# A change to a kernel

A Trainium2 kernel in Tile. Each change is traced through the code before it is run; then its result is given, and at the end why.

## The inputs

From the reference program:

~~~python
D_MODEL = 1024
BATCH = 1
SEQ = 256
DEPTH = 2
F32 = jnp.float32
MEM_LEN = 256
HEAD_DIM = 64
BLOCK = 128
SWA_HEADS = 8
SWA_KV_HEADS = 2
WINDOW = 128
S5_WIDTH = 512
S5_GROUP = 16
S5_GROUPS = S5_WIDTH // S5_GROUP
S5_STATE = 64
CONV_WIDTH = 512
CONV_K = 31
DIFF_HEADS = 4
DIFF_V_DIM = 2 * HEAD_DIM
CROSS_HEADS = 4
CROSS_HEAD_DIM = 128
CROSS_WIDTH = CROSS_HEADS * CROSS_HEAD_DIM
FFN_DIM = 2816
N_BRANCHES = 4
A_Q = SWA_HEADS * HEAD_DIM
A_KV = SWA_KV_HEADS * HEAD_DIM
D_QK = DIFF_HEADS * 2 * HEAD_DIM
D_V = DIFF_HEADS * DIFF_V_DIM
CONV_IN = 2 * CONV_WIDTH
GATE_COLS = N_BRANCHES * D_MODEL
MIX_IN = A_Q + 2 * A_KV + 2 * D_QK + D_V + S5_WIDTH + CONV_IN + GATE_COLS
MIX_SPLITS = (A_Q, A_Q + A_KV, A_Q + 2 * A_KV, A_Q + 2 * A_KV + D_QK, A_Q + 2 * A_KV + 2 * D_QK, A_Q + 2 * A_KV + 2 * D_QK + D_V, A_Q + 2 * A_KV + 2 * D_QK + D_V + S5_WIDTH, A_Q + 2 * A_KV + 2 * D_QK + D_V + S5_WIDTH + CONV_IN)
DEEPNORM_ALPHA = (2.0 * DEPTH) ** 0.25
~~~

The reference program's inputs, by name, type and shape:

~~~text
x: float32 [1, 256, 1024]
mem: float32 [1, 256, 1024]
ffn1_w_in: float32 [2, 1024, 5632]
ffn1_w_out: float32 [2, 2816, 1024]
ffn1_ln_g: float32 [2, 1024]
ffn1_ln_b: float32 [2, 1024]
mix_w_in: float32 [2, 1024, 7936]
swa_sinks: float32 [2, 8]
swa_proj: float32 [2, 512, 1024]
s5_a_re: float32 [2, 32, 64]
s5_a_im: float32 [2, 32, 64]
s5_log_step: float32 [2, 32]
s5_b_re: float32 [2, 32, 64, 16]
s5_b_im: float32 [2, 32, 64, 16]
s5_c_re: float32 [2, 32, 16, 64]
s5_c_im: float32 [2, 32, 16, 64]
s5_d: float32 [2, 512]
s5_glu_w: float32 [2, 512, 512]
s5_glu_b: float32 [2, 512]
s5_proj: float32 [2, 512, 1024]
conv_w: float32 [2, 31, 512]
conv_b: float32 [2, 512]
conv_ln_g: float32 [2, 512]
conv_ln_b: float32 [2, 512]
conv_proj: float32 [2, 512, 1024]
diff_lq1: float32 [2, 64]
diff_lk1: float32 [2, 64]
diff_lq2: float32 [2, 64]
diff_lk2: float32 [2, 64]
diff_norm_g: float32 [2, 128]
diff_proj: float32 [2, 512, 1024]
mix_w_out: float32 [2, 1024, 1024]
mix_ln_g: float32 [2, 1024]
mix_ln_b: float32 [2, 1024]
mem_ln_g: float32 [1024]
mem_ln_b: float32 [1024]
cross_wq: float32 [2, 1024, 512]
cross_wkv: float32 [2, 1024, 1024]
cross_wo: float32 [2, 512, 1024]
cross_ln_g: float32 [2, 1024]
cross_ln_b: float32 [2, 1024]
ffn2_w_in: float32 [2, 1024, 5632]
ffn2_w_out: float32 [2, 2816, 1024]
ffn2_ln_g: float32 [2, 1024]
ffn2_ln_b: float32 [2, 1024]
~~~

## The kernel

This version passes the check below. Parts that the changes do not touch are left out, as marked.

~~~python
import math
from contextlib import ExitStack
import concourse.bass as bass
import concourse.tile as tile
from concourse import mybir
from concourse._compat import with_exitstack
F32 = mybir.dt.float32
F32R = mybir.dt.float32r
I32 = mybir.dt.int32
BF16 = mybir.dt.bfloat16
AF = mybir.ActivationFunctionType
ALU = mybir.AluOpType
AX = mybir.AxisListType
P = 128
D = 1024
SEQ = 256
DEPTH = 2
FFN = 2816
ALPHA = (2.0 * DEPTH) ** 0.25
EPS = 1e-5
NEG = -1e30
GELU_C = math.sqrt(2.0 / math.pi)
C_AQ, C_AK, C_DQ, C_DK, C_DV, C_SU, C_CU, C_GL = 0, 512, 768, 1280, 1792, 2304, 2816, 3840
NRAW = 3
CAP_FFN = 10
CAP_MIX = 6
CAP_MIX_END = 14
N4 = 35
N2 = 12
POOL_CONV = (3,)
SLIP = 0.0
FILL = 5.0
class Half:
    def __init__(self, hi, lo, n):
        self.h = hi.rearrange("p (k n) -> p k n", n=n)
        self.l = lo.rearrange("p (k n) -> p k n", n=n)
class Weights:
    def __init__(self, nc, V, S, raw_pool, new_tile, units):
        self.V, self.S = V, S
        self.nc, self.raw_pool, self.new_tile, self.units = nc, raw_pool, new_tile, units
        self.n_dma = self.n_split = self.n_taken = self.n_freed = 0
        self.raw, self.ready = {}, {}
        self.cap = CAP_FFN
        self.hold = False
    def _dma(self, parts=1):
        u = self.n_dma
        key, ap, k, n = self.units[u]
        t = self.raw_pool.tile([P, 2048], F32, tag="raw", name="raw")
# ... lines 49 to 58 left out
        self.raw[u] = t
        self.n_dma += 1
    def _split(self):
        i = self.n_split
        u, h = divmod(i, 2)
        while self.n_dma <= u:
            self._dma()
        src = self.raw[u][:, h * 1024:(h + 1) * 1024]
        hi, lo = self.new_tile(F32R), self.new_tile(F32R)
        self.S.copy(out=hi, in_=src)
        self.V.tensor_tensor(out=lo, in0=src, in1=hi.bitcast(F32), op=ALU.subtract)
        self.ready[i] = Half(hi, lo, self.units[u][3])
        self.n_split += 1
    def pump(self, n=1):
        while n > 0 and not self.hold and self.n_split < 2 * len(self.units) and self.n_split - self.n_freed < self.cap:
            self._split()
            n -= 1
        while self.n_dma < len(self.units) and 2 * (self.n_dma - NRAW + 1) <= self.n_split:
            self._dma()
    def take(self, key):
        i = self.n_taken
        if i >= self.n_split:
            self._split()
        self.pump()
        assert self.units[i // 2][0] == key, (self.units[i // 2][0], key)
        self.n_taken += 1
        return self.ready.pop(i)
    def free(self, n=1):
        self.n_freed += n
        self.pump()
class Pace:
    COST = {"pe": (0.0, 0.00042), "dve": (0.07, 0.00104), "act": (0.03, 0.00093), "pool": (0.1, 0.0022)}
    AHEAD = 6.0
    def __init__(self):
        self.t = dict.fromkeys(self.COST, 0.0)
        self.ready = {}
        self.last = 0.0
    def wrap(self, eng, name):
        return Paced(self, eng, name)
    def issue(self, name, op, out, ins):
        n = math.prod(out.shape[1:])
        if name == "pe":
            n *= 2 if op == "transpose" else 4 if ins[0].dtype == F32 else 1
        start = max(self.t[name], self.t["pe"] - self.AHEAD)
        for x in ins:
            for k in self.parts(x):
                e, t = self.ready.get(k, (name, 0.0))
                if e != "pe" or name != "pe":
                    start = max(start, t + (0.12 if e == name else 0.2))
        c0, c1 = self.COST[name]
        end = self.t[name] = start + c0 + c1 * n
        for k in self.parts(out):
            self.ready[k] = name, end
        self.last = max(self.last, end)
    def parts(self, x):
        size = 1 + sum((n - 1) * abs(st) for st, n in list(x.ap)[1:])
        o = x.offset % max(1, list(x.ap)[0][0])
        return [(x.tensor.name, i) for i in range(o // 128, (o + size - 1) // 128 + 1)]
class Paced:
    def __init__(self, pace, eng, name):
        self.pace, self.eng, self.name = pace, eng, name
    def __getattr__(self, op):
        f = getattr(self.eng, op)
        def emit(*a, **k):
            aps = [x for x in list(a) + [v for n, v in k.items() if n not in ("out", "accum_out")] if hasattr(x, "tensor")]
            out = k["out"] if "out" in k else aps.pop(0)
            if "dma" not in op:
                self.pace.issue(self.name, op, out, aps)
            return f(*a, **k)
        return emit
@with_exitstack
def hybrid_decoder_kernel(ctx: ExitStack, tc: tile.TileContext, io, dbg=None, depth=DEPTH):
    nc = tc.nc
    V, S, G, T = nc.vector, nc.scalar, nc.gpsimd, nc.tensor
    out = io["out"]
    if dbg and "_pe" in dbg:
        T = dbg["_pe"](T)
    pace = Pace()
    est = pace.t
    T, V, S, G = (pace.wrap(e, n) for e, n in ((T, "pe"), (V, "dve"), (S, "act"), (G, "pool")))
    def mark(name):
        if dbg and "_mark" in dbg:
            dbg["_mark"](name)
    const = ctx.enter_context(tc.tile_pool(name="const", bufs=1))
    raw_pool = ctx.enter_context(tc.tile_pool(name="raw", bufs=NRAW))
    p4 = ctx.enter_context(tc.tile_pool(name="p4", bufs=N4))
    p2 = ctx.enter_context(tc.tile_pool(name="p2", bufs=N2))
    small = ctx.enter_context(tc.tile_pool(name="small", bufs=24))
    psum = ctx.enter_context(tc.tile_pool(name="psum", bufs=8, space=bass.MemoryType.PSUM))
    dram = ctx.enter_context(tc.tile_pool(name="dram", bufs=1, space=bass.MemoryType.DRAM))
    ctx.enter_context(tc.manual_schedule())
    def ps():
        return psum.tile([P, 512], F32, tag="b", name="b")
    def t4(dt=F32):
        return p4.tile([P, 1024], dt, tag="s4", name="s4")
    def t2(dt=F32):
        return p2.tile([P, 512], dt, tag="s2", name="s2")
    def sm(n=16):
        return small.tile([P, 32], F32, tag="sm", name="sm")[:, 0:n]
    def dump(name, ap):
        if dbg is not None and name in dbg:
            nc.sync.dma_start(out=dbg[name], in_=ap)
    def mm3(o, lh, ll, rh, rl, start, stop, skip=False):
        T.matmul(o, lh, rh, start=start, stop=False, skip_group_check=skip)
        T.matmul(o, lh, rl, start=False, stop=False, skip_group_check=skip)
        T.matmul(o, ll, rh, start=False, stop=stop, skip_group_check=skip)
    def mm(o, lhsT, rhs, start=True, stop=True, skip=False):
        T.matmul(o, lhsT, rhs, start=start, stop=stop, skip_group_check=skip)
    def tt(eng, o, a, b, op):
        eng.tensor_tensor(out=o, in0=a, in1=b, op=op)
    def stt(o, a, s, b, op0, op1):
        V.scalar_tensor_tensor(out=o, in0=a, scalar=s, in1=b, op0=op0, op1=op1)
    def ts(eng, o, a, s1, s2, op0, op1):
        eng.tensor_scalar(out=o, in0=a, scalar1=s1, scalar2=s2, op0=op0, op1=op1)
    def w_cols(key, ap, c0):
        rows = ap.shape[0]
        return [(key, ap[r:r + 512, c0:c0 + 512].rearrange("(k p) n -> p k n", p=P), 4, 512) for r in range(0, rows, 512)]
    def w_256(key, ap, c0):
        return [(key, ap[:, c0:c0 + 256].rearrange("(k p) n -> p k n", p=P), 8, 256)]
    def w_rows(key, ap, r0):
        return [(key, ap[r0:r0 + 256, :].rearrange("(k p) n -> p k n", p=P), 2, 1024)]
    def ffn_units(w_in, w_out):
        u = w_cols("gate0", w_in, 0) + w_cols("up0", w_in, FFN)
        u += w_256("gate", w_in, 512) + w_256("up", w_in, FFN + 512)
        u += w_rows("out", w_out, 0) + w_rows("out", w_out, 256)
        for s in range(3, 11):
            u += w_256("gate", w_in, s * 256) + w_256("up", w_in, FFN + s * 256)
            if s < 9:
                u += w_rows("out", w_out, (s - 1) * 256)
        for s in range(8, 11):
            u += w_rows("out", w_out, s * 256)
        return u
    MIX_ORDER = (3, 0, "swa_proj", 1, "glu", "diff_proj", "s5_proj", 2, "conv_proj")
# ... lines 192 to 214 left out
    W = Weights(nc, V, S, raw_pool, t4, units)
# ... lines 216 to 224 left out
    ident = const.tile([P, P], F32, name="ident")
    G.iota(iota[:, 0:P], pattern=[[1, P]], base=0, channel_multiplier=-1, allow_small_or_imprecise_dtypes=True)
    G.tensor_scalar(out=ident, in0=iota[:, 0:P], scalar1=0.0, scalar2=1.0, op0=ALU.is_equal, op1=ALU.mult)
    mhalf = const.tile([P, 8], F32, name="mhalf")
    G.memset(mhalf, -0.5)
    def bcast_rows(dst, row):
        nc.sync.dma_start(out=dst, in_=row.partition_broadcast(P))
    def transpose_blocks(src, nb):
        b = ps()
        for i in range(nb):
            T.transpose(b[:, i * P:(i + 1) * P], src[:, i * P:(i + 1) * P], ident)
        return b
    def split_psum(b, hi, lo, scale=None):
        if scale is None:
            S.copy(out=hi, in_=b)
            tt(V, lo, b, hi.bitcast(F32), ALU.subtract)
        else:
            S.activation(out=hi, in_=b, func=AF.Copy if isinstance(scale, float) else AF.Identity, scale=scale)
            stt(lo, b, scale, hi.bitcast(F32), ALU.mult, ALU.subtract)
    def new_T():
        return [[t4(F32R), t4(F32R)], [t4(F32R), t4(F32R)]]
    def emit_T(xc, xT, c):
        for h in range(2):
            b = transpose_blocks(xc[:, h * 512:(h + 1) * 512], 4)
            hi, lo = (xT[s][h].rearrange("p (k t) -> p k t", t=SEQ)[:, :, c * P:(c + 1) * P] for s in range(2))
            split_psum(b.rearrange("p (k t) -> p k t", t=P), hi, lo)
    def xs(xT, s, kc, c=None):
        t = xT[s][kc // 4][:, (kc % 4) * SEQ:(kc % 4 + 1) * SEQ]
        return t if c is None else t[:, c * P:(c + 1) * P]
    def rstd(r, var, eps):
        n = r.shape[1]
        V.tensor_scalar(out=r, in0=var, scalar1=eps, scalar2=None, op0=ALU.add)
        tt(G, r, r, mhalf[:, 0:n], ALU.pow)
    class Norm:
        def __init__(self, z, g, b, eps):
            self.z, self.g, self.b, self.eps = z, g, b, eps
            self.st, self.mv, self.r = sm(12), sm(2), sm(1)
        def half(self, h, bank=None, f=None):
            s = slice(h * 512, (h + 1) * 512)
            if bank is not None:
                stt(self.z[:, s], bank, f, self.z[:, s], ALU.mult, ALU.add)
            V.bn_stats(out=self.st[:, h * 6:(h + 1) * 6], in_=self.z[:, s])
        def scale(self):
            V.bn_aggr(out=self.mv, in_=self.st)
            V.tensor_scalar(out=self.r, in0=self.mv[:, 1:2], scalar1=self.eps, scalar2=None, op0=ALU.add)
            tt(G, self.r, self.r, mhalf[:, 0:1], ALU.pow)
        def apply(self, h):
            s = slice(h * 512, (h + 1) * 512)
            stt(self.z[:, s], self.z[:, s], self.mv[:, 0:1], self.g[:, s], ALU.subtract, ALU.mult)
            stt(self.z[:, s], self.z[:, s], self.r, self.b[:, s], ALU.mult, ALU.add)
        def finish(self, pump):
            self.scale()
            if pump:
                W.pump()
            self.apply(0)
            self.apply(1)
    def block_norm(xc, g, b):
        return Norm(xc, g, b, EPS / (ALPHA * ALPHA))
    def load_ln(g_row, b_row):
        g, b = t4(), t4()
        bcast_rows(g, g_row)
        bcast_rows(b, b_row)
        return g, b
    lanes, ready = {}, {}
    gens, fill = [], []
    clock = [0]
    def lane(name, tasks):
        lanes[name] = list(tasks)
    def run_task(name, q):
        _, key, f = q.pop(0)
        pace.last = 0.0
        wait = f() or 0.0
        ready[name, key] = pace.last + 0.2 + wait
    def tick():
        clock[0] += 1
        W.pump()
        for g in list(gens):
            if next(g, None) is None:
                gens.remove(g)
        for name, q in lanes.items():
            if q and q[0][0] <= clock[0] and ready.get((name, q[0][1]), 0.0) <= est["pe"] + SLIP:
                run_task(name, q)
        while fill and est["dve"] < est["pe"] + FILL:
            fill.pop(0)()
    def ensure(name):
        q = lanes.get(name, [])
        while q:
            run_task(name, q)
    def prod_tok(keys, xT, nk, before_c1=None, done=None):
        hv = {}
        banks = [[None, None] for _ in keys]
        for c in range(2):
            for i, key in enumerate(keys):
                b = ps()
                for kc in range(nk):
                    if before_c1 and c == 0 and i == len(keys) - 1 and kc == nk - 4:
                        before_c1()
                    if c == 0 and kc % 2 == 0:
                        hv[i, kc // 2] = W.take(key)
                    w = hv[i, kc // 2]
                    if before_c1 and c == 0 and i == 0:
                        mm(b, xs(xT, 0, kc, c), w.h[:, kc % 2], kc == 0, False)
                        mm(b, xs(xT, 0, kc, c), w.l[:, kc % 2], False, False)
                        if kc == nk - 1:
                            for k in range(nk):
                                mm(b, xs(xT, 1, k, c), hv[i, k // 2].h[:, k % 2], False, k == nk - 1)
                    else:
                        mm3(b, xs(xT, 0, kc, c), xs(xT, 1, kc, c), w.h[:, kc % 2], w.l[:, kc % 2], kc == 0, kc == nk - 1)
                    if c == 1 and kc % 2 == 1:
                        W.free()
                    if kc % 4 == 3:
                        tick()
                banks[i][c] = b
                if done:
                    done(i, c, b)
        return banks
    def prod_feat(key, xT, nk, mid=None):
        banks = [ps(), ps()]
        for kh in range(nk // 2):
            if mid and kh == nk // 2 - 1:
                mid()
            w = W.take(key)
            for m in range(4):
                o = banks[m // 2][:, (m % 2) * SEQ:(m % 2 + 1) * SEQ]
                for k in range(2):
                    kc = kh * 2 + k
                    mm3(o, w.h[:, k, m * P:(m + 1) * P], w.l[:, k, m * P:(m + 1) * P], xs(xT, 0, kc), xs(xT, 1, kc), kc == 0 and m % 2 == 0, kc == nk - 1, skip=True)
            W.free()
            tick()
        return banks
    def ffn(xT, x, ln, before_c1, after_start=None, res=None, cap_end=CAP_FFN):
        gb, ub = prod_tok(("gate0", "up0"), xT, 8, before_c1)
        th = []
        for c in range(2):
            t = t2()
            S.activation(out=t, in_=gb[c], func=AF.Tanh, scale=0.5)
            stt(t, t, 1.0, gb[c], ALU.add, ALU.mult)
# ... lines 362 to 382 left out
        def step_mid(bk):
            t, hi, lo = t2(), t2(F32R), t2(F32R)
            S.activation(out=t, in_=bk[0], func=AF.Tanh, scale=0.5)
            stt(t, t, 1.0, bk[0], ALU.add, ALU.mult)
            tt(V, t, t, bk[1], ALU.mult)
            S.copy(out=hi, in_=t)
            tt(V, lo, t, hi.bitcast(F32), ALU.subtract)
            return hi.rearrange("p (f t) -> p f t", t=SEQ), lo.rearrange("p (f t) -> p f t", t=SEQ)
# ... lines 391 to 393 left out
        def out_mm(w, gT, f, c, h):
            mm3(acc[c][h], gT[0][:, f, c * P:(c + 1) * P], gT[1][:, f, c * P:(c + 1) * P],
                w.h[:, 0, h * 512:(h + 1) * 512], w.l[:, 0, h * 512:(h + 1) * 512], done[c][h] == 0, done[c][h] == n_f - 1)
            done[c][h] += 1
        def step_out(gT, nf):
            for f in range(nf):
                w = W.take("out")
                for c in range(2):
                    for h in range(2):
                        out_mm(w, gT, f, c, h)
                W.free()
                tick()
        g0 = (t4(F32R).rearrange("p (f t) -> p f t", t=SEQ), t4(F32R).rearrange("p (f t) -> p f t", t=SEQ))
        def start_T():
            for c in range(2):
                b = transpose_blocks(th[c], 4)
                split_psum(b.rearrange("p (f t) -> p f t", t=P), g0[0][:, :, c * P:(c + 1) * P], g0[1][:, :, c * P:(c + 1) * P])
# ... lines 411 to 415 left out
        for s in range(3, 11):
            pend.append(step_mid(step_in()))
            if s < 9:
                step_out(pend.pop(0), 2)
            if s == 9:
                w_ln = load_ln(*ln)
        ws = [(W.take("out"), W.take("out")) for _ in pend]
        W.cap = cap_end
        for c in range(2):
            nm = block_norm(x[c], *w_ln)
            for h in range(2):
                for i, (w2, gT) in enumerate(zip(ws, pend)):
                    if c == 1 and h == 1 and i == 2 and res is not False:
                        emit_T(x[0], res, 0)
                    for f in range(2):
                        out_mm(w2[f], gT, f, c, h)
                nm.half(h, acc[c][h], 0.25 / ALPHA)
                if c == 0 or h == 0:
                    tick()
            if c == 1:
                W.free(6)
            nm.finish(c == 1)
            if c == 0 and res is None:
                res = new_T()
        W.cap = CAP_FFN
        return x, res
    memD = [[dram.tile([P, 1024], F32, name=f"memT{s}{h}") for h in range(2)] for s in range(2)]
    def mem_norm():
        W.cap = CAP_FFN - 2
        g, b = load_ln(io["mem_ln_g"], io["mem_ln_b"])
        mem = [t4(), t4()]
        for c in range(2):
            nc.sync.dma_start(out=mem[c], in_=m_in[0, c])
        for _ in range(3):
# ... lines 450 to 468 left out
        W.cap = CAP_FFN
    memT = []
    def mem_load():
        mT = new_T()
        for s in range(2):
            for h in range(2):
                nc.sync.dma_start(out=mT[s][h].bitcast(F32), in_=memD[s][h])
        memT.append(mT)
    def cross(l, xT, x, before_c1):
        mT = memT.pop()
        W.cap = CAP_FFN
        kb = prod_feat("kv", mT, 8, before_c1)
        kT = t4()
        for m in range(2):
            S.copy(out=kT[:, m * 512:(m + 1) * 512], in_=kb[m])
        qb = prod_tok(("wq",), xT, 8)[0]
        sc = 1.0 / math.sqrt(128.0)
        e_all, qTs, sbs = [], [], []
        def q_copy(c):
            q = t2()
            if c:
                V.tensor_copy(out=q, in_=qb[c])
            else:
                S.copy(out=q, in_=qb[c])
            return q
        def q_trans(c):
            b = transpose_blocks(qs[c], 4)
            qT = t2()
            if c:
                V.tensor_copy(out=qT, in_=b)
            else:
                S.copy(out=qT, in_=b)
            qTs.append(qT)
        def scores(c):
            e = t4()
            mx, sums = sm(4), sm(4)
            sb = [ps(), ps()]
            for h in range(4):
                mm(sb[h // 2][:, (h % 2) * 256:(h % 2 + 1) * 256], qTs[c][:, h * P:(h + 1) * P], kT[:, h * 256:(h + 1) * 256])
            for i in range(2):
                V.tensor_reduce(out=mx[:, 2 * i:2 * i + 2], in_=sb[i].rearrange("p (h k) -> p h k", k=256), axis=AX.X, op=ALU.max)
# ... lines 510 to 517 left out
            tt(V, e3, e3, r.unsqueeze(2).to_broadcast([P, 4, 256]), ALU.mult)
            e_all.append(e)
        v = t4()
        hv = [W.take("kv") for _ in range(4)]
        def v_half(b, c, k0, k1):
            for kc in range(k0, k1):
                w = hv[kc // 2]
                mm3(b, xs(mT, 0, kc, c), xs(mT, 1, kc, c), w.h[:, kc % 2], w.l[:, kc % 2], kc == 0, kc == 7)
                if c == 1 and kc % 2 == 1:
                    W.free()
            tick()
        W.hold = True
        qs = [q_copy(0), q_copy(1)]
        q_trans(0)
        vb = [ps(), ps()]
        v_half(vb[0], 0, 0, 4)
        q_trans(1)
        scores(0)
        v_half(vb[0], 0, 4, 8)
        S.copy(out=v[:, 0:512], in_=vb[0])
        scores(1)
        v_half(vb[1], 1, 0, 4)
        v_half(vb[1], 1, 4, 8)
        S.copy(out=v[:, 512:1024], in_=vb[1])
        w_ln = load_ln(io["cross_ln_g"][l], io["cross_ln_b"][l])
        oT = (t4(F32R), t4(F32R))
        pTs = {}
        def trans(c):
            pT = pTs[c] = t4()
            for i in range(2):
                b = transpose_blocks(e_all[c][:, i * 512:(i + 1) * 512], 4)
                if i:
                    S.copy(out=pT[:, i * 512:(i + 1) * 512], in_=b)
                else:
                    V.tensor_copy(out=pT[:, i * 512:(i + 1) * 512], in_=b)
        def pv(c):
            pT = pTs[c]
            ob = ps()
            for h in range(4):
                for mt in range(2):
                    mm(ob[:, h * P:(h + 1) * P], v[:, mt * 512 + h * P:mt * 512 + (h + 1) * P],
                       pT[:, (2 * h + mt) * P:(2 * h + mt + 1) * P], mt == 0, mt == 1)
            o3 = [o.rearrange("p (k t) -> p k t", t=SEQ)[:, :, c * P:(c + 1) * P] for o in oT]
            split_psum(ob.rearrange("p (k t) -> p k t", t=P), o3[0], o3[1])
        ws = [[W.take("wo"), W.take("wo")], [W.take("wo"), W.take("wo")]]
        def wo(c, before_end=None):
            nm = block_norm(x[c], *w_ln)
            for h in range(2):
                bk = ps()
                for kc in range(4):
                    if before_end and h == 1 and kc == 3:
                        before_end()
                    w = ws[h][kc // 2]
                    mm3(bk, oT[0][:, kc * SEQ + c * P:kc * SEQ + (c + 1) * P], oT[1][:, kc * SEQ + c * P:kc * SEQ + (c + 1) * P],
                        w.h[:, kc % 2], w.l[:, kc % 2], kc == 0, kc == 3)
                nm.half(h, bk, 1.0 / ALPHA)
                if c == 0 or h == 0:
                    tick()
            if c == 1:
                W.free(4)
            nm.finish(c == 1)
        W.hold = False
        trans(0)
        trans(1)
        pv(0)
        pv(1)
        wo(0)
        res = new_T()
        wo(1, lambda: emit_T(x[0], res, 0))
        return x, res
    NL = DEPTH
    prm = {}
    def load_params():
        rows = t2()[:, 0:P]
        rows2 = t4()[:, 0:512]
        V.memset(rows, 0.0)
        nc.sync.dma_start(out=rows[0:32], in_=io["s5_a_re"].rearrange("l (j a) p -> (l j) (a p)", a=2))
        nc.sync.dma_start(out=rows[32:64], in_=io["s5_a_im"].rearrange("l (j a) p -> (l j) (a p)", a=2))
        nc.sync.dma_start(out=rows[64:66], in_=io["diff_norm_g"])
        ls = sm(2)
        nc.sync.dma_start(out=ls[96:128], in_=io["s5_log_step"].rearrange("l (j a) -> (l j) a", a=2))
        yield 1
        yield 1
        V.tensor_copy(out=rows[96:128].rearrange("q (a p) -> q a p", a=2), in_=ls[96:128].unsqueeze(2).to_broadcast([32, 2, 64]))
# ... lines 602 to 609 left out
        for _ in range(4):
# ... lines 611 to 613 left out
        pa = const.tile([P, P], F32, name="pa")
        V.tensor_copy(out=pa, in_=b[:, 0:P])
# ... lines 616 to 618 left out
        pc = const.tile([P, 4, 72], F32, name="pc")
        V.tensor_copy(out=pc, in_=b[:, 0:288].rearrange("p (m r) -> p m r", m=4))
        ts(V, pc[:, :, 0:62], pc[:, :, 0:62], 0.5, None, ALU.mult, ALU.bypass)
        ts(V, pc[:, :, 64:66], pc[:, :, 64:66], 0.5, None, ALU.mult, ALU.bypass)
        ph = const.tile([P, 4, 4], F32, name="ph")
        ts(V, ph, pc[:, :, 68:72], 0.5, None, ALU.mult, ALU.bypass)
        ng = const.tile([P, 2], F32, name="ng")
# ... lines 626 to 629 left out
        sink = const.tile([P, NL, 8], F32, name="sink")
# ... lines 631 to 638 left out
        V.tensor_reduce(out=sums, in_=pr.rearrange("p i l d -> p (i l) d"), axis=AX.X, op=ALU.add)
        ex = sm(4)
        S.activation(out=ex, in_=sums, func=AF.Exp)
        nlam = const.tile([P, NL], F32, name="nlam")
# ... lines 643 to 647 left out
    def make_biases():
        biasA = const.tile([P, 8, 256], BF16, name="biasA")
        biasD = const.tile([P, 4, 256], BF16, name="biasD")
# ... lines 651 to 661 left out
        mask = const.tile([P, 12], F32, name="mask")
# ... lines 663 to 665 left out
        V.tensor_scalar(out=it, in0=it, scalar1=4, scalar2=None, op0=ALU.logical_shift_right)
        V.tensor_copy(out=v, in_=it)
# ... lines 668 to 673 left out
    def s5_scalars():
# ... lines 675 to 677 left out
        keep = const.tile([P, 5, 32], F32, name="s5k")
        n_ = [0]
        def w():
            n_[0] += 1
            return work[:, n_[0] - 1]
# ... lines 683 to 746 left out
        V.reciprocal(out=den, in_=den)
# ... lines 748 to 756 left out
        pw = const.tile([P, 8, 2, 32], F32, name="pw")
        V.tensor_copy(out=pw[:, 0, 0], in_=ct)
        V.tensor_copy(out=pw[:, 0, 1], in_=st_)
# ... lines 760 to 767 left out
        m4 = const.tile([P, 32], F32, name="m4")
# ... lines 769 to 771 left out
    def cmul(o, a, b, conj, tmp, eng=None):
        e = eng or V
        m0, m1 = tmp
        tt(e, m0, a[0], b[0], ALU.mult)
        tt(e, m1, a[1], b[1], ALU.mult)
        tt(e, o[0], m0, m1, ALU.add if conj else ALU.subtract)
        tt(e, m0, a[1], b[0], ALU.mult)
        tt(e, m1, a[0], b[1], ALU.mult)
        tt(e, o[1], m0, m1, ALU.subtract if conj else ALU.add)
    s5_raw = {}
    def s5_load(l):
        bn = t2()
        bv = [bn[:, i * 256:(i + 1) * 256].rearrange("p (j c) -> p j c", j=16) for i in range(2)]
        cn = [t2(), t2()]
        for i, n in enumerate(("s5_b_re", "s5_b_im")):
            nc.sync.dma_start(out=bv[i], in_=io[n][l].rearrange("(j a) p c -> (a p) j c", a=2))
        for t, n in zip(cn, ("s5_c_re", "s5_c_im")):
            src = io[n][l].rearrange("(q g) c p -> (g c) q p", q=4)
            for a in range(2):
                nc.sync.dma_start(out=t.rearrange("p (q a s) -> p q a s", q=4, a=2)[:, :, a], in_=src)
        s5_raw[l] = bv, cn
    def s5_prepare(l, res):
# ... lines 794 to 810 left out
        B = [t4(), t4()]
# ... lines 812 to 825 left out
        E = [t4(), t4()]
# ... lines 827 to 836 left out
        for h in range(2):
            BR = [t4(), t4()]
# ... lines 839 to 850 left out
        res[l] = (E, B4, Ckv, C4v, Kt)
    uD = [dram.tile([512, SEQ], F32, name=f"u{l}") for l in range(DEPTH)]
    yD = [dram.tile([512, SEQ], F32, name=f"y{l}") for l in range(DEPTH)]
    gpad = const.tile([P, 4, SEQ + 30], F32, name="gpad")
    G.memset(gpad[:, :, 0:30], 0.0)
    def mixer(l, xT, x, before_c1, s5):
# ... lines 857 to 859 left out
        L = {}
        def s5_u():
            nc.scalar.dma_start(out=uD[l].rearrange("(q p) t -> p q t", p=P), in_=u3)
            return 4.0
        def s5_gather():
            U = L["U"] = t4()
            src = uD[l].rearrange("(j g c) (s b) -> g s c j b", g=2, c=16, s=4)
            for g in range(2):
                for s in range(4):
                    r = g * 64 + s * 16
                    nc.scalar.dma_start(out=U[r:r + 16].rearrange("p (j b) -> p j b", j=16), in_=src[g, s])
            return 7.0
        MV, Wm, MT = {}, {}, {}
        def s5_pad(h, i):
            if "E" not in L:
                for g in gens:
                    for _ in g:
                        pass
                gens.clear()
                L.update(zip(("E", "B4", "Ck", "C4", "K"), s5.pop(l)))
            bp = MV[h, i] = t4()
            bv = bp.rearrange("p (j g s c) -> p j g s c", j=8, g=2, s=4)
            for g in range(2):
                S.activation(out=bv[:, :, g], in_=L["B4"][i][:, :, 8 * h:8 * h + 8].rearrange("p s j c -> p j s c"), func=AF.Identity, scale=mask[:, 8 + g:9 + g])
        def s5_mv(h, i):
            bp, mv = MV[h, i], t4()
            for u in range(2):
                b = transpose_blocks(bp[:, u * 512:(u + 1) * 512], 4)
                S.copy(out=mv[:, u * 512:(u + 1) * 512], in_=b)
            MV[h, i] = mv
        def s5_w(h):
            hs = slice(8 * h, 8 * h + 8)
            for i in range(2):
                Wm[h, i] = t4()
            for i, g in ((i, g) for i in range(2) for g in range(2)):
                wv = Wm[h, i].rearrange("p (j g s c) -> p j g s c", j=8, g=2, s=4)
                m = mask[:, 8 + g:9 + g]
                S.activation(out=wv[:, :, g, 0:3], in_=L["Ck"][i][:, 1:4, hs].rearrange("p s j c -> p j s c"), func=AF.Identity, scale=m)
                S.activation(out=wv[:, :, g, 3], in_=L["C4"][i][:, hs], func=AF.Identity, scale=m)
        def s5_mt(h):
            MT[h] = t4()
            mv = MT[h].rearrange("p (j g c) -> p j g c", j=8, g=2)
            kv = L["K"][:, h * 512:(h + 1) * 512].rearrange("p (j c) -> p j c", j=8)
            for g in range(2):
                S.activation(out=mv[:, :, g], in_=kv, func=AF.Identity, scale=mask[:, 4 * g:4 * g + 1])
                for s in range(1, 4):
                    o = mv[:, :, g, 16 * s:64]
                    stt(o, kv[:, :, 0:64 - 16 * s], mask[:, 4 * g + s:4 * g + s + 1], o, ALU.mult, ALU.add)
        def s5_in(h):
            U = L["U"]
# ... lines 910 to 931 left out
        def s5_state(h):
# ... lines 933 to 937 left out
            X = [x_[:, hs].rearrange("p (j b) -> p j b", j=8) for x_ in L["X"]]
# ... lines 939 to 947 left out
        def s5_out(h):
            U, X = L["U"], L["X"]
            yb = ps()
            for j in range(8):
                o = yb[:, j * 64:(j + 1) * 64]
                c = slice((8 * h + j) * 64, (8 * h + j + 1) * 64)
                mm(o, MT[h][:, j * P:(j + 1) * P], U[:, c], True, False)
                mm(o, Wm[h, 0][:, j * P:(j + 1) * P], X[0][:, c], False, False)
                mm(o, Wm[h, 1][:, j * P:(j + 1) * P], X[1][:, c], False, True)
            if h == 0:
                L["Y"] = t4()
            S.copy(out=L["Y"][:, h * 512:(h + 1) * 512], in_=yb)
        def s5_scatter():
            Y = L.pop("Y")
            dst = yD[l].rearrange("(j g c) (s b) -> g s c j b", g=2, c=16, s=4)
            for g in range(2):
                for s in range(4):
                    r = g * 64 + s * 16
                    nc.scalar.dma_start(out=dst[g, s], in_=Y[r:r + 16].rearrange("p (j b) -> p j b", j=16))
            return 7.0
        def s5_y():
            yT = L["yT"] = t4()
            nc.scalar.dma_start(out=yT.rearrange("p (q t) -> p q t", q=4), in_=yD[l].rearrange("(q p) t -> p q t", p=P))
            return 6.0
# ... lines 972 to 996 left out
        W.cap = CAP_MIX
# ... lines 998 to 1025 left out
        c3 = t4().rearrange("p (m t) -> p m t", m=4)
        def conv_taps(m, k0, k1):
            for k in range(k0, k1):
                w = pc[:, m, l * 31 + k:l * 31 + k + 1]
                src = gpad[:, m, k:k + SEQ]
                if m in POOL_CONV:
                    if k == 0:
                        ts(G, c3[:, m], src, w, pc[:, m, 62 + l:63 + l], ALU.mult, ALU.add)
                    else:
                        t = t2()[:, 0:SEQ]
                        ts(G, t, src, w, 0.0, ALU.mult, ALU.add)
                        tt(G, c3[:, m], c3[:, m], t, ALU.add)
                elif k == 0:
                    ts(V, c3[:, m], src, w, pc[:, m, 62 + l:63 + l], ALU.mult, ALU.add)
                else:
                    stt(c3[:, m], src, w, c3[:, m], ALU.mult, ALU.add)
# ... lines 1042 to 1055 left out
        def conv_act():
            hT = L["hT"] = (t4(F32R), t4(F32R))
            for i in range(2):
                b = ps()
                for m in range(2):
                    for c in range(2):
                        T.transpose(b[:, m * SEQ + c * P:m * SEQ + (c + 1) * P], cn[c][:, (2 * i + m) * P:(2 * i + m + 1) * P], ident)
                t, y = t2(), t2()
                for m in range(2):
                    mm_ = 2 * i + m
# ... lines 1066 to 1068 left out
                stt(y, t, 1.0, y, ALU.add, ALU.mult)
                s = slice(i * 512, (i + 1) * 512)
                S.copy(out=hT[0][:, s], in_=y)
                tt(V, hT[1][:, s], y, hT[0][:, s].bitcast(F32), ALU.subtract)
        for k in range(31):
            for m in range(4):
                fill.append(lambda m=m, k=k: conv_taps(m, k, k + 1))
        mark("akv")
        kb = ps()
        for h in range(2):
            w = W.take("kv")
            for m in range(2):
                for k in range(4):
                    kc = 4 * h + k
                    mm3(kb[:, m * SEQ:(m + 1) * SEQ], w.h[:, k, m * P:(m + 1) * P], w.l[:, k, m * P:(m + 1) * P],
                        xs(xT, 0, kc), xs(xT, 1, kc), kc == 0 and m == 0, kc == 7, skip=True)
            W.free()
            tick()
        akv = t2()
        S.copy(out=akv, in_=kb)
        akT = akv[:, 0:SEQ]
        aqb = prod_feat("aq", xT, 8)
# ... lines 1091 to 1094 left out
        S.copy(out=av, in_=b[:, 0:SEQ].rearrange("p (c d) -> p c d", c=2))
# ... lines 1096 to 1130 left out
        def transposed(e0, e1, n):
            o0, o1 = t2(), t4()
            b = transpose_blocks(e0, n)
            S.copy(out=o0[:, 0:n * P], in_=b[:, 0:n * P])
            for i in range(n // 2):
                b = transpose_blocks(e1[:, i * 512:(i + 1) * 512], 4)
                S.copy(out=o1[:, i * 512:(i + 1) * 512], in_=b)
            return o0, o1
        biasA, biasD = prm["biasA"], prm["biasD"]
        osb, dosb = [], []
        def swa_scores(t, c):
            head = lambda r: (r // 2) * 4 + 2 * t + r % 2
            scores(("a", t), c, lambda r, c: aq3[64 * (r // 2):64 * (r // 2) + 64, 2 * t + r % 2, c * P:(c + 1) * P],
                   lambda r, s: akT[64 * (r // 2):64 * (r // 2) + 64, s], lambda r: biasA[:, head(r)])
        def swa_soft(t):
            snk = prm["sink"][:, l].rearrange("p (g u i) -> p g u i", g=2, u=2)[:, :, t]
            s4 = sm(4)
            V.tensor_copy(out=s4.rearrange("p (g i) -> p g i", g=2), in_=snk)
            att["a", t] = softmax(("a", t), s4)[0:3]
        def swa_trans(t):
            e0, e1, r = att["a", t]
            att["a", t] = (*transposed(e0, e1, 4), r)
        def halves(o):
            if not o:
                t = t4()
                o.extend([t[:, 0:512], t[:, 512:1024]])
            return o
# ... lines 1158 to 1173 left out
        def swa_end():
            aoT = L["aoT"] = (t4(F32R), t4(F32R))
            for c in range(2):
                b = transpose_blocks(osb[c], 4)
                o3 = [o.rearrange("p (k t) -> p k t", t=SEQ)[:, :, c * P:(c + 1) * P] for o in aoT]
                split_psum(b.rearrange("p (k t) -> p k t", t=P), o3[0], o3[1])
        def attention_lane(name, scores, soft, trans, pv, end):
            o = [(scores, 0, 1), (scores, 0, 0), (soft, 0), (scores, 1, 1), (scores, 1, 0), (trans, 0), (soft, 1), (pv, 0), (trans, 1), (pv, 1)]
            lane(name, [(0, ("s", t) if f is scores else t, lambda f=f, t=t, k=k: f(t, *k)) for f, t, *k in o] + [(0, 1, end)])
# ... lines 1183 to 1191 left out
        def diff_scores(t, c):
            hd = lambda r: 2 * t + r % 2
            scores(("d", t), c, lambda r, c: dq3[64 * (r // 2):64 * (r // 2) + 64, hd(r), c * P:(c + 1) * P],
                   lambda r, s: dk3[64 * (r // 2):64 * (r // 2) + 64, hd(r), s], lambda r: biasD[:, hd(r)])
# ... lines 1196 to 1208 left out
        def diff_trans(t):
            e0, e1, ra = att["d", t]
            att["d", t] = (*transposed(e0, e1, 2), ra)
# ... lines 1212 to 1232 left out
        def diff_end():
            doT = L["doT"] = (t4(F32R), t4(F32R))
            for c in range(2):
                b = transpose_blocks(dosb[c], 4)
                o3 = [o.rearrange("p (k t) -> p k t", t=SEQ)[:, :, c * P:(c + 1) * P] for o in doT]
                split_psum(b.rearrange("p (k t) -> p k t", t=P), o3[0], o3[1], scale=prm["ng"][:, l:l + 1])
        attention_lane("diff", diff_scores, diff_soft, diff_trans, diff_pv, diff_end)
        merged = []
        def gate(br):
            if br not in gates:
                gates[br] = [t4(), t4()]
            gs = gates[br]
            for h in range(1 if br == 3 else 0, 2):
                bk = prod_tok(("gl",), xT, 8)[0]
                for c in range(2):
                    S.activation(out=gs[c][:, h * 512:(h + 1) * 512], in_=bk[c], func=AF.Tanh, scale=0.5)
        def project(key, oT, br, first=False):
            gs = gates.pop(br)
            if first:
                merged.extend([t4(), t4()])
            oT2 = [[oT[0]], [oT[1]]]
            for h in range(2):
                bk = prod_tok((key,), oT2, 4)[0]
                s = slice(h * 512, (h + 1) * 512)
                for c in range(2):
                    if first:
                        stt(merged[c][:, s], gs[c][:, s], 1.0, bk[c], ALU.add, ALU.mult)
                    else:
                        stt(gs[c][:, s], gs[c][:, s], 1.0, bk[c], ALU.add, ALU.mult)
                        tt(G, merged[c][:, s], merged[c][:, s], gs[c][:, s], ALU.add)
# ... lines 1263 to 1277 left out
        for kh in range(2):
# ... lines 1279 to 1287 left out
        for i in range(2):
# ... lines 1289 to 1295 left out
            hi, lo = (o[:, s].rearrange("p (q b s) -> p q s b", q=2, s=4) for o in sT)
            S.copy(out=hi, in_=tv)
            tt(V, lo, tv, hi.bitcast(F32), ALU.subtract)
        mark("proj d")
        ensure("diff")
        dump(f"diff{l}", L["doT"][0].bitcast(F32))
        project("diff_proj", L["doT"], 3)
        dump(f"s5o{l}", sT[0].bitcast(F32))
        project("s5_proj", sT, 1)
        mark("gate c")
        while fill:
            fill.pop(0)()
        lane("conv", [(0, 0, conv_norm), (0, 0, conv_act)])
        ready["conv", 0] = max(est["dve"], est["pool"]) + 0.4
        gate(2)
        mark("proj c")
        ensure("conv")
        dump(f"conv{l}", L["hT"][0].bitcast(F32))
        w_ln = load_ln(io["mix_ln_g"][l], io["mix_ln_b"][l])
        mem_load()
        gs = gates.pop(2)
        mT = new_T()
        def merge_last(h, c, b):
            if h == 0 and c == 1:
                emit_T(merged[0], mT, 0)
            s = slice(h * 512, (h + 1) * 512)
            stt(gs[c][:, s], gs[c][:, s], 1.0, b, ALU.add, ALU.mult)
            tt(V, merged[c][:, s], merged[c][:, s], gs[c][:, s], ALU.add)
        prod_tok(("conv_proj", "conv_proj"), [[L["hT"][0]], [L["hT"][1]]], 4, None, merge_last)
        dump(f"merged{l}", merged[0])
        mark("mix out")
        W.cap = CAP_MIX_END
        hv = {}
        for c in range(2):
            nm = block_norm(x[c], *w_ln)
            for h in range(2):
                b = ps()
                for kc in range(8):
                    if c == 0 and kc % 2 == 0:
                        hv[h, kc // 2] = W.take("mix_out")
                    if c == 0 and h == 0 and kc == 4:
                        emit_T(merged[1], mT, 1)
                    if c == 1 and h == 1 and kc == 6:
                        emit_T(x[0], res, 0)
                    w = hv[h, kc // 2]
                    mm3(b, xs(mT, 0, kc, c), xs(mT, 1, kc, c), w.h[:, kc % 2], w.l[:, kc % 2], kc == 0, kc == 7)
                    if kc % 4 == 3 and not (c == 1 and h == 1):
                        tick()
                nm.half(h, b, 0.5 / ALPHA)
            if c == 1:
                W.free(8)
            nm.finish(c == 1)
            if c == 0:
                res = new_T()
        return x, res
    xT = new_T()
    emit_T(x[0], xT, 0)
    def prepare(l):
        s5_load(l)
        if l == 0:
            make_biases()
            yield from load_params()
        else:
            for _ in range(6):
                yield 1
        yield from s5_prepare(l, s5)
    s5 = {}
    for l in range(depth):
        mark(f"ffn1 {l}")
        x, nT = ffn(xT, x, (io["ffn1_ln_g"][l], io["ffn1_ln_b"][l]), lambda: emit_T(x[1], xT, 1), prepare(l))
        xT = nT
        dump(f"ffn1_{l}", x[0])
        mark(f"mixer {l}")
        x, nT = mixer(l, xT, x, lambda: emit_T(x[1], xT, 1), s5)
        xT = nT
        dump(f"mix_{l}", x[0])
        mark(f"cross {l}")
        x, nT = cross(l, xT, x, lambda: emit_T(x[1], xT, 1))
        xT = nT
        dump(f"cross_{l}", x[0])
        last = l == depth - 1
        mark(f"ffn2 {l}")
        x, nT = ffn(xT, x, (io["ffn2_ln_g"][l], io["ffn2_ln_b"][l]), lambda: emit_T(x[1], xT, 1), res=False if last else None, cap_end=CAP_FFN + 2)
        xT = nT
        dump(f"ffn2_{l}", x[0])
    o = out.rearrange("b (c p) d -> b c p d", p=P)
    for c in range(2):
        for h in range(2):
            nc.sync.dma_start(out=o[0, c, :, h * 512:(h + 1) * 512], in_=x[c][:, h * 512:(h + 1) * 512])
_INS = ['x', 'mem', 'ffn1_w_in', 'ffn1_w_out', 'ffn1_ln_g', 'ffn1_ln_b', 'mix_w_in', 'swa_sinks', 'swa_proj',
# ... lines 1386 to 1389 left out
        'cross_wq', 'cross_wkv', 'cross_wo', 'cross_ln_g', 'cross_ln_b',
        'ffn2_w_in', 'ffn2_w_out', 'ffn2_ln_g', 'ffn2_ln_b']
_OUTS = [((1, 256, 1024), 'float32')]
def kernel(**inputs):
# ... lines 1394 to 1399 left out
    arrays, io = {}, {}
    for name in _INS:
        a = _np.ascontiguousarray(inputs[name])
        arrays[f"in_{name}_dram"] = a
        io[name] = nc.dram_tensor(f"in_{name}_dram", a.shape, _mybir.dt.from_np(a.dtype), kind="ExternalInput").ap()
    io["out"] = nc.dram_tensor("out_0_dram", _OUTS[0][0], _mybir.dt.float32, kind="ExternalOutput").ap()
# ... lines 1406 to 1410 left out
~~~

## The check

Each version is built for the chip and then run in the instruction-level simulator with its race detector on. The run must end, and the outputs must be finite and agree with the reference within bounds. A version can fail by a data race, a semaphore race, a deadlock, NaN or inf, wrong values, a read of memory that it has not written, or a refusal by the build. The simulator fills memory that was never written with NaN and refuses most reads of bytes that still belong to an earlier tile. Tile gives a tile its slot at its first write; tiles of one tag take their slots in the order in which the code first writes them, while other ready work may be reordered; a deadlock over slots is found when the kernel is built.

## Change 1, to the kernel above

~~~diff
--- before.py
+++ after.py
@@ -24,9 +24,9 @@
 NRAW = 3
 CAP_FFN = 10
 CAP_MIX = 6
-CAP_MIX_END = 14
-N4 = 35
-N2 = 12
+CAP_MIX_END = 9
+N4 = 37
+N2 = 9
 POOL_CONV = (3,)
 SLIP = 0.0
 FILL = 5.0
@@ -95,7 +95,7 @@
         self.last = 0.0
     def wrap(self, eng, name):
         return Paced(self, eng, name)
-    def issue(self, name, op, out, ins):
+    def issue(self, name, op, out, ins, accum):
         n = math.prod(out.shape[1:])
         if name == "pe":
             n *= 2 if op == "transpose" else 4 if ins[0].dtype == F32 else 1
@@ -106,6 +106,8 @@
                 if e != "pe" or name != "pe":
                     start = max(start, t + (0.12 if e == name else 0.2))
         c0, c1 = self.COST[name]
+        if accum and name == "act":
+            c0 += 0.23
         end = self.t[name] = start + c0 + c1 * n
         for k in self.parts(out):
             self.ready[k] = name, end
@@ -123,7 +125,7 @@
             aps = [x for x in list(a) + [v for n, v in k.items() if n not in ("out", "accum_out")] if hasattr(x, "tensor")]
             out = k["out"] if "out" in k else aps.pop(0)
             if "dma" not in op:
-                self.pace.issue(self.name, op, out, aps)
+                self.pace.issue(self.name, op, out, aps, "accum_out" in k)
             return f(*a, **k)
         return emit
 @with_exitstack
@@ -143,7 +145,7 @@
     raw_pool = ctx.enter_context(tc.tile_pool(name="raw", bufs=NRAW))
     p4 = ctx.enter_context(tc.tile_pool(name="p4", bufs=N4))
     p2 = ctx.enter_context(tc.tile_pool(name="p2", bufs=N2))
-    small = ctx.enter_context(tc.tile_pool(name="small", bufs=24))
+    small = ctx.enter_context(tc.tile_pool(name="small", bufs=16))
     psum = ctx.enter_context(tc.tile_pool(name="psum", bufs=8, space=bass.MemoryType.PSUM))
     dram = ctx.enter_context(tc.tile_pool(name="dram", bufs=1, space=bass.MemoryType.DRAM))
     ctx.enter_context(tc.manual_schedule())
@@ -243,8 +245,8 @@
             stt(lo, b, scale, hi.bitcast(F32), ALU.mult, ALU.subtract)
     def new_T():
         return [[t4(F32R), t4(F32R)], [t4(F32R), t4(F32R)]]
-    def emit_T(xc, xT, c):
-        for h in range(2):
+    def emit_T(xc, xT, c, halves=(0, 1)):
+        for h in halves:
             b = transpose_blocks(xc[:, h * 512:(h + 1) * 512], 4)
             hi, lo = (xT[s][h].rearrange("p (k t) -> p k t", t=SEQ)[:, :, c * P:(c + 1) * P] for s in range(2))
             split_psum(b.rearrange("p (k t) -> p k t", t=P), hi, lo)
@@ -286,7 +288,7 @@
         bcast_rows(b, b_row)
         return g, b
     lanes, ready = {}, {}
-    gens, fill = [], []
+    gens, fill, pfill = [], [], []
     clock = [0]
     def lane(name, tasks):
         lanes[name] = list(tasks)
@@ -306,6 +308,8 @@
                 run_task(name, q)
         while fill and est["dve"] < est["pe"] + FILL:
             fill.pop(0)()
+        while pfill and est["pool"] < est["pe"] + FILL:
+            pfill.pop(0)()
     def ensure(name):
         q = lanes.get(name, [])
         while q:
@@ -317,8 +321,8 @@
             for i, key in enumerate(keys):
                 b = ps()
                 for kc in range(nk):
-                    if before_c1 and c == 0 and i == len(keys) - 1 and kc == nk - 4:
-                        before_c1()
+                    if before_c1 and c == 0 and i == len(keys) - 1 and kc in (nk - 5, nk - 2):
+                        before_c1((0,) if kc == nk - 5 else (1,))
                     if c == 0 and kc % 2 == 0:
                         hv[i, kc // 2] = W.take(key)
                     w = hv[i, kc // 2]
@@ -341,10 +345,10 @@
     def prod_feat(key, xT, nk, mid=None):
         banks = [ps(), ps()]
         for kh in range(nk // 2):
-            if mid and kh == nk // 2 - 1:
-                mid()
             w = W.take(key)
             for m in range(4):
+                if mid and kh == nk // 2 - 1 and m % 2 == 0:
+                    mid((m // 2,))
                 o = banks[m // 2][:, (m % 2) * SEQ:(m % 2 + 1) * SEQ]
                 for k in range(2):
                     kc = kh * 2 + k
@@ -425,9 +429,9 @@
             nm = block_norm(x[c], *w_ln)
             for h in range(2):
                 for i, (w2, gT) in enumerate(zip(ws, pend)):
-                    if c == 1 and h == 1 and i == 2 and res is not False:
-                        emit_T(x[0], res, 0)
                     for f in range(2):
+                        if c == 1 and h == 1 and f == 1 and i > 0 and res is not False:
+                            emit_T(x[0], res, 0, (i - 1,))
                         out_mm(w2[f], gT, f, c, h)
                 nm.half(h, acc[c][h], 0.25 / ALPHA)
                 if c == 0 or h == 0:
@@ -481,16 +485,15 @@
         kT = t4()
         for m in range(2):
             S.copy(out=kT[:, m * 512:(m + 1) * 512], in_=kb[m])
-        qb = prod_tok(("wq",), xT, 8)[0]
         sc = 1.0 / math.sqrt(128.0)
-        e_all, qTs, sbs = [], [], []
-        def q_copy(c):
-            q = t2()
+        e_all, qs, qTs = [], [], []
+        def q_copy(_, c, b):
+            qs.append(t2())
             if c:
-                V.tensor_copy(out=q, in_=qb[c])
+                V.tensor_copy(out=qs[c], in_=b)
             else:
-                S.copy(out=q, in_=qb[c])
-            return q
+                S.copy(out=qs[c], in_=b)
+        prod_tok(("wq",), xT, 8, None, q_copy)
         def q_trans(c):
             b = transpose_blocks(qs[c], 4)
             qT = t2()
@@ -527,7 +530,6 @@
                     W.free()
             tick()
         W.hold = True
-        qs = [q_copy(0), q_copy(1)]
         q_trans(0)
         vb = [ps(), ps()]
         v_half(vb[0], 0, 0, 4)
@@ -565,8 +567,8 @@
             for h in range(2):
                 bk = ps()
                 for kc in range(4):
-                    if before_end and h == 1 and kc == 3:
-                        before_end()
+                    if before_end and h == 1 and kc in (1, 3):
+                        before_end((kc // 2,))
                     w = ws[h][kc // 2]
                     mm3(bk, oT[0][:, kc * SEQ + c * P:kc * SEQ + (c + 1) * P], oT[1][:, kc * SEQ + c * P:kc * SEQ + (c + 1) * P],
                         w.h[:, kc % 2], w.l[:, kc % 2], kc == 0, kc == 3)
@@ -583,7 +585,7 @@
         pv(1)
         wo(0)
         res = new_T()
-        wo(1, lambda: emit_T(x[0], res, 0))
+        wo(1, lambda hs: emit_T(x[0], res, 0, hs))
         return x, res
     NL = DEPTH
     prm = {}
@@ -1072,7 +1074,7 @@
                 tt(V, hT[1][:, s], y, hT[0][:, s].bitcast(F32), ALU.subtract)
         for k in range(31):
             for m in range(4):
-                fill.append(lambda m=m, k=k: conv_taps(m, k, k + 1))
+                (pfill if m in POOL_CONV else fill).append(lambda m=m, k=k: conv_taps(m, k, k + 1))
         mark("akv")
         kb = ps()
         for h in range(2):
@@ -1303,8 +1305,9 @@
         dump(f"s5o{l}", sT[0].bitcast(F32))
         project("s5_proj", sT, 1)
         mark("gate c")
-        while fill:
-            fill.pop(0)()
+        for q in (fill, pfill):
+            while q:
+                q.pop(0)()
         lane("conv", [(0, 0, conv_norm), (0, 0, conv_act)])
         ready["conv", 0] = max(est["dve"], est["pool"]) + 0.4
         gate(2)
@@ -1312,7 +1315,6 @@
         ensure("conv")
         dump(f"conv{l}", L["hT"][0].bitcast(F32))
         w_ln = load_ln(io["mix_ln_g"][l], io["mix_ln_b"][l])
-        mem_load()
         gs = gates.pop(2)
         mT = new_T()
         def merge_last(h, c, b):
@@ -1324,7 +1326,7 @@
         prod_tok(("conv_proj", "conv_proj"), [[L["hT"][0]], [L["hT"][1]]], 4, None, merge_last)
         dump(f"merged{l}", merged[0])
         mark("mix out")
-        W.cap = CAP_MIX_END
+        W.cap = CAP_FFN
         hv = {}
         for c in range(2):
             nm = block_norm(x[c], *w_ln)
@@ -1333,20 +1335,22 @@
                 for kc in range(8):
                     if c == 0 and kc % 2 == 0:
                         hv[h, kc // 2] = W.take("mix_out")
-                    if c == 0 and h == 0 and kc == 4:
-                        emit_T(merged[1], mT, 1)
-                    if c == 1 and h == 1 and kc == 6:
-                        emit_T(x[0], res, 0)
+                    if c == 0 and h == 1 and kc in (2, 4):
+                        emit_T(merged[1], mT, 1, (kc // 2 - 1,))
+                    if c == 1 and h == 1 and kc in (5, 7):
+                        emit_T(x[0], res, 0, (kc // 2 - 2,))
                     w = hv[h, kc // 2]
                     mm3(b, xs(mT, 0, kc, c), xs(mT, 1, kc, c), w.h[:, kc % 2], w.l[:, kc % 2], kc == 0, kc == 7)
                     if kc % 4 == 3 and not (c == 1 and h == 1):
                         tick()
                 nm.half(h, b, 0.5 / ALPHA)
-            if c == 1:
-                W.free(8)
+                if c == 1:
+                    W.free(4)
             nm.finish(c == 1)
             if c == 0:
+                mem_load()
                 res = new_T()
+                W.cap = CAP_MIX_END
         return x, res
     xT = new_T()
     emit_T(x[0], xT, 0)
@@ -1362,20 +1366,20 @@
     s5 = {}
     for l in range(depth):
         mark(f"ffn1 {l}")
-        x, nT = ffn(xT, x, (io["ffn1_ln_g"][l], io["ffn1_ln_b"][l]), lambda: emit_T(x[1], xT, 1), prepare(l))
+        x, nT = ffn(xT, x, (io["ffn1_ln_g"][l], io["ffn1_ln_b"][l]), lambda hs: emit_T(x[1], xT, 1, hs), prepare(l))
         xT = nT
         dump(f"ffn1_{l}", x[0])
         mark(f"mixer {l}")
-        x, nT = mixer(l, xT, x, lambda: emit_T(x[1], xT, 1), s5)
+        x, nT = mixer(l, xT, x, lambda hs: emit_T(x[1], xT, 1, hs), s5)
         xT = nT
         dump(f"mix_{l}", x[0])
         mark(f"cross {l}")
-        x, nT = cross(l, xT, x, lambda: emit_T(x[1], xT, 1))
+        x, nT = cross(l, xT, x, lambda hs: emit_T(x[1], xT, 1, hs))
         xT = nT
         dump(f"cross_{l}", x[0])
         last = l == depth - 1
         mark(f"ffn2 {l}")
-        x, nT = ffn(xT, x, (io["ffn2_ln_g"][l], io["ffn2_ln_b"][l]), lambda: emit_T(x[1], xT, 1), res=False if last else None, cap_end=CAP_FFN + 2)
+        x, nT = ffn(xT, x, (io["ffn2_ln_g"][l], io["ffn2_ln_b"][l]), lambda hs: emit_T(x[1], xT, 1, hs), res=False if last else None, cap_end=CAP_FFN + 2)
         xT = nT
         dump(f"ffn2_{l}", x[0])
     o = out.rearrange("b (c p) d -> b c p d", p=P)
~~~

### Trace

1. The diff in order.
- `CAP_MIX_END` goes 14→9, `N4` 35→37 (tag s4), `N2` 12→9 (tag s2).
- `Pace.issue` gains `accum`; only the estimate changes. `small` bufs go 24→16.
- `emit_T` gains `halves`. `pfill` is a new list drained in `tick`.
- `prod_tok`, `prod_feat`, the `ffn` end and `wo` call the transposes half by half.
- `cross`: `q_copy` becomes the `done` callback of `prod_tok`, `qs` is a list and `sbs` goes.
- `mixer`: taps of m=3 go to `pfill`, both lists are flushed, `mem_load` moves, the caps change, and transposes and frees move.
- The lambdas take `hs`.

2. Space. Per partition, s4 goes 35·4096=143360 → 151552, s2 goes 24576 → 18432, and small goes 24·128=3072 → 2048. The net growth is +1024 bytes. The raw pool is 3·8192=24576. Printed constants: ident 512, mhalf 32, pa 512, pc 1152, ph 64, ng 32, sink 64, nlam 32, biasA 4096, biasD 2048, mask 64, s5k 640, pw 2048, m4 128, gpad 4576, total 16000. The sum is 151552+18432+2048+24576+16000=212608, against about 212,800 bytes (about 208 KiB). The remainder is about 200 bytes. The Trainium skill's SBUF page puts the usable space at about 208 KiB after the descriptor scratch. Constants in unprinted lines (where `iota` is made, and parts of `load_params`) could use the remainder. The printed sum fits, but the space stays open by a small margin.

3. `prod_tok` halves. With nk=8 and the last key, c=0, the calls come at kc=3 with `(0,)` and kc=6 with `(1,)`. Do any c=0 matmuls read the columns being written? They read `xs(xT, s, kc, 0)`, columns 0:128 of each 256, while `emit_T(x[1], xT, 1)` writes 128:256. The first c=1 read is after both calls. With one key, i=0 is also the last key and the hi/lo split path still reads only c=0. Both halves are covered exactly once.

4. `prod_feat` halves. At kh=3, m=0 gives `mid((0,))` and m=2 gives `mid((1,))`. The printed caller is `cross`, whose operand is `mT`, while the lambda writes `xT`. Could the transposes disturb the open accumulation? They take a fresh `ps()` bank: two open banks plus one or two transient, of 8. The PSUM page says a start clears bits only in its own bank and quadrants, so the open sums keep theirs. `xT` is complete before the "wq" product.

5. `ffn` end. `pend` ends with s=8, 9, 10, so i runs 0..2. With c=1, h=1, f=1: i=1 gives half 0 and i=2 gives half 1. `x[0]` was finished by `nm.finish` of c=0, and `res` was made just after. `wo`: kc=1 gives (0,), kc=3 gives (1,). Mix out: kc=2→0 and 4→1 for `merged[1]` in c=0, h=1, ahead of all c=1 reads of `mT`; kc=5→0 and 7→1 for `x[0]`. No half is skipped or doubled.

6. Is `merged[1]` final when transposed? `merge_last` runs inside `prod_tok`, and its last call is (h=1, c=1), before the mix-out loop. `merged[0]` is transposed at the entry of (0,1), after (0,0) and (1,0). Yes.

7. `cross` names. `done(i, c, b)` matches `q_copy(_, c, b)`. At c=0 the append makes index 0, at c=1 index 1; `q_trans` reads `qs[c]` later. `sbs` has no printed use; part of `scores` is unprinted. The q copies are now traced right behind their own bank, so banks live shorter than before.

8. `pfill`. For m=3, k=0 writes `c3[:, 3]`, and k=1..30 accumulate; FIFO popping keeps that order. Each tap's `t` is written and read by Pool in the same call. The Trainium skill's GPSIMD page warns that a Pool read of another core's partitions needs a wait; these reads stay on the same partitions, and `c3` and `gpad` are Tile-tracked. Operands are SBUF, legal for Pool. Both lists are emptied before lane "conv" is created, so `conv_norm` sees all 31 taps, and none leaks into the next layer.

9. s4 slots in mix out. With cap 10: 20 split tiles, mT 4, x 2, ln 2, merged 2 = 30 in c=0, plus at most the two gate tiles. After c=0, `merged` is dead: 20+4+2+2, memT 4, res 4 = 36 of 37. The old form had cap 14 and early memT; it reached 28+4+2+2+4=40 against 35 and relied on c=1 matmuls freeing slots. Is the new order blocked anywhere? `W.cap` drops to 9 and `W.free(4)` follows each c=1 column half, matching 4 takes per h and 8 in all. In `cross`, memT 4 + xT 4 + x 2 + kT 1 + 20 = 31, then xT dies. No s4 cycle appears.

10. `mem_load` moved to after c=0 of mix out. Its tiles are written by DMA from `memD` before `cross` calls `memT.pop()`. One load, one pop per layer.

11. s2 with 9 slots. The `ffn` end holds three hi/lo pairs plus one `t` = 7; the two `th` are dead by then. `s5_load` holds three more, from the start of `prepare`; whether they outlive s=9 depends on unprinted `s5_prepare`. If so, the count is 10. In the attention lanes, each can hold about three (`e0`, `e0`, `o0`), with `akv`, `av` and a tap temporary alongside: near 9 if both lanes overlap. `softmax` and `scores` are not printed. This stays open, as does small at 16, where a norm takes 3 and softmax a few per task.

12. `accum` is passed by the only caller, so no TypeError. Higher ACT estimates delay lane tasks; `ensure` still forces them before consumers.

13. Weighing. No wrong order, name or index was found. The riskiest change is the smaller s2 pool, a possible slot deadlock, then the small space margin. The riskiest moved access, the transposes of `merged[1]`, is closed by their position in c=0 ahead of the c=1 `xs(mT, ...)` reads. The s4 load is lighter than before. The forecast is a pass, with deadlock as the main alternative.

Verdict before the run: it passes the check (chance of passing: 70 in 100).

### Result

The version passed the check.

## Why change 1 passed

A near version deadlocked:

~~~text
DeadlockException: Deadlock detected!
Tile s4_5189 (needed by I-5191, InstTensorTensor from kernel.py::129) is waiting for a slot of tag 's4' (without tag= or offset=, a tile's tag is its name) of pool 'p4' (bufs=35); all of that tag's slots are held by s4_4978, s4_4979, s4_4988, s4_4989, s4_5026, s4_5027, s4_5030, s4_5031, s4_5032, s4_5033, s4_5038, s4_5039, s4_5040, s4_5041, s4_5079, s4_5080, s4_5089, s4_5090, s4_5118, s4_5119, s4_5128, s4_5129, s4_5140, s4_5141, s4_5150, s4_5151, s4_5162, s4_5163, s4_5166, s4_5167, s4_5178, s4_5179, s4_5188, s4_77, s4_78.
[cut]
~~~

From that version to this one (the hunks that bear on the fault; 8 others are left out):

~~~diff
--- before.py
+++ after.py
@@ -25,7 +25,7 @@
 CAP_FFN = 10
 CAP_MIX = 6
-CAP_MIX_END = 14
-N4 = 35
-N2 = 12
+CAP_MIX_END = 9
+N4 = 37
+N2 = 9
 POOL_CONV = (3,)
 SLIP = 0.0
@@ -1315,5 +1316,4 @@
         dump(f"conv{l}", L["hT"][0].bitcast(F32))
         w_ln = load_ln(io["mix_ln_g"][l], io["mix_ln_b"][l])
-        mem_load()
         gs = gates.pop(2)
         mT = new_T()
@@ -1327,5 +1327,5 @@
         dump(f"merged{l}", merged[0])
         mark("mix out")
-        W.cap = CAP_MIX_END
+        W.cap = CAP_FFN
         hv = {}
         for c in range(2):
@@ -1345,9 +1345,11 @@
                         tick()
                 nm.half(h, b, 0.5 / ALPHA)
-            if c == 1:
-                W.free(8)
+                if c == 1:
+                    W.free(4)
             nm.finish(c == 1)
             if c == 0:
+                mem_load()
                 res = new_T()
+                W.cap = CAP_MIX_END
         return x, res
     xT = new_T()
~~~

The tight place is tag `s4` during mix out. `emit_T(merged[1], mT, 1, (kc // 2 - 1,))` now runs at `h == 1`. Until its copies run, no c=1 matmul can read `mT`, so no weight half is released.

`W.cap = CAP_FFN` and `mem_load()` after c=0 keep the queues open. They leave 20 weight tiles, x 2, norm rows 2, `mT` 4 and `merged[1]`: 29 of 37. A bound for c=1 is 20+2+2+4+4 (memT)+4 (`res`) = 36; `res` is first written at `kc == 5` of h=1, after the first `W.free(4)`, so the sum is not reached.

The near version had cap 14, early `mem_load()` and 35 slots. Tile ids share the instruction count (tile s4_5189, I-5191), so the holders can likely be placed:
- 5026–5027 norm rows
- 5030–5033 memT
- 5038–5041 `mT`
- 77–78 likely x
- 23 weight tiles

The waiting tile is the twelfth half's `lo`, at the tick ending c=0, h=0. The `lo` writes of `mT` stand behind it on Vector's in-order queue, and the `hi` copies stand behind the thirteenth half's `hi` on Scalar's. PE had likely already read `merged[1]`, which is absent from the list.

The passing kernel had the same cap but transposed at `kc == 4` of h=0, with ten halves out: 20+12+1 = 33 of 35. The rule comes from the code's order, which `tc.manual_schedule()` fixes on each engine, and Tile's slots: a slot wait must not precede, on its own queue, the work that leads to the release.

On a chip. No chip run of this version is shown, and a pass in the simulator leaves that open.

The trace in hindsight. The forecast was right. Step 9 decided it: it counted 36 of 37 and noted that the old form, at 40 against 35, "relied on c=1 matmuls freeing slots". It did not ask what those matmuls need. Step 6 settled only that `merged[1]` was final, not how many weight splits the `mT` copies of the later transposes stand behind. So the tight link was counted but not named; step 13 ranked s2 and the space sum as riskier. The 36 in step 9 is a bound and not a load that is reached: `res` gets its slots only at its first write, after four halves are freed. The sums in step 2 recount to 212608, with about 200 bytes left. The pass settles that the build found room and that s2 at 9 and small at 16 do not deadlock. Steps 2, 7 and 11 touched left-out lines and marked them open.

To carry over. When a change delays an in-loop transpose, count the prefetched weight tiles that can be traced before its copies on the same engines. Under `tc.manual_schedule()`, those tiles plus all live tiles of the tag that cannot be released before the copies run must fit the slots, if the prefetched tiles are released only by matmuls that read the copies.
